# A change to a kernel

A Trainium2 kernel in raw Bass. Each change is traced through the code before it is run; then its result is given, and at the end why.

## The inputs

From the reference program:

~~~python
D_MODEL = 1024
BATCH = 1
SEQ = 512
DEPTH = 1
NSA_HEADS = 16
NSA_KV_GROUPS = 2
NSA_HEADS_PER_GROUP = NSA_HEADS // NSA_KV_GROUPS
NSA_HEAD_DIM = 64
CMP_BLOCK = 32
CMP_STRIDE = 16
CMP_HIDDEN = 256
SLC_BLOCK = 64
SLC_TOPN = 16
WINDOW = 512
Q_BLOCK = 128
ROPE_THETA = 500000.0
ROPE_DIM = NSA_HEAD_DIM // 4
FORCED_SCORE = 1.0e4
RET_HEADS = 8
RET_KEY_DIM = 64
RET_VAL_DIM = 128
RET_CHUNK = 128
RET_ROPE_THETA = 10000.0
D_FF = 2816
EPS = 1e-6
GN_EPS = 1e-5
NEG_INF = -1e30
NSA_Q_W = NSA_HEADS * NSA_HEAD_DIM
NSA_KV_W = NSA_KV_GROUPS * NSA_HEAD_DIM
NSA_GATE_W = 3 * NSA_HEADS
RET_QK_W = RET_HEADS * RET_KEY_DIM
RET_V_W = RET_HEADS * RET_VAL_DIM
IN_WIDTHS = (NSA_Q_W, NSA_KV_W, NSA_KV_W, NSA_KV_W, NSA_KV_W, NSA_KV_W, NSA_KV_W,
             NSA_GATE_W, RET_QK_W, RET_QK_W, RET_V_W, RET_V_W, 2 * D_MODEL)
D_IN = sum(IN_WIDTHS)
CHUNK = 64
D_MIX = D_MODEL
DIFF_HEADS = 4
DIFF_QK_DIM = 64
DIFF_V_DIM = 2 * DIFF_QK_DIM
DIFF_WIDTH = DIFF_HEADS * DIFF_V_DIM
def setup_inputs(seed=0):
    out = dict(first_inputs(seed))
    for name, value in second_inputs(seed + 1).items():
        if name != "x":
            out[name + "_2"] = value
    return out
def setup_inputs(seed=0):
    import zlib
    import numpy as np
    out = dict(_drawn_inputs(seed))
    spreads = {}
    factors = {'ffn1_norm': 5.458,
     'mix_norm': 4.074,
     'cmp_pos_emb': 3.727,
     'ret_gn_gain': 8.0,
     'ffn2_norm': 7.522,
     'final_norm': 2.933,
     'rel_bias_2': 3.162,
     'ada_b_2': 4.879,
     'norm_g_2': 3.673,
     'diff_q_norm_2': 8.0,
     'diff_k_norm_2': 8.0,
     'diff_lambda_2': 5.944,
     'diff_sub_norm_2': 4.576,
     'mla_q_a_norm_2': 8.0,
     'mla_kv_a_norm_2': 8.0,
     'w_uq_2': 3.551,
     'w_uk_2': 3.914,
     'mla_q_norm_2': 8.0,
     'mla_k_norm_2': 8.0}
    for name, (base, spread) in spreads.items():
        noise = np.random.default_rng([zlib.crc32(name.encode()), seed]).standard_normal(out[name].shape)
        drawn = base * np.exp(spread * noise) if base else spread * noise
        out[name] = __import__('jax').numpy.asarray(drawn.astype(out[name].dtype))
    for name, factor in factors.items():
        out[name] = (out[name] * factor).astype(out[name].dtype)
    return out
~~~

## The kernel

This version passes the check below. Parts that the changes do not touch are left out, as marked.

~~~python
from contextlib import ExitStack
import math
import numpy as np
import concourse.bass as bass
from concourse import mybir
F32 = mybir.dt.float32
F32R = mybir.dt.float32r
BF16 = mybir.dt.bfloat16
I32 = mybir.dt.int32
ALU = mybir.AluOpType
ACT = mybir.ActivationFunctionType
AX = mybir.AxisListType.X
P = 128
S = 512
# ... lines 15 to 51 left out
G_DQ, G_DK, G_SUB, G_QA, G_KVA, G_QN, G_QP, G_KN, G_KP, G_LAM = 48, 49, 50, 51, 53, 54, 55, 56, 57, 58
# ... lines 53 to 81 left out
        seen = np.zeros((P, NCP), np.float32)
# ... lines 83 to 97 left out
def build(nc, A, out):
    ctx = ExitStack()
    with ctx:
        ctx.enter_context(nc.allow_non_contiguous_dma(reason="short vectors of one number a feature"))
        names = {}
        def sem(name):
            if name not in names:
                names[name] = ctx.enter_context(nc.semaphore(name))
            return names[name]
        base = [16512]
        def at(name, shape, dt, offset=None):
# ... lines 109 to 115 left out
        col = at("col", [P, G_END], F32)
# ... lines 117 to 228 left out
        ckr = at("ckr", [P, 2, S], F32, ARENA + 44 * KB)
        c_hi = at("c_hi", [P, 3, S], F32R, ARENA + 48 * KB)
        c_lo = at("c_lo", [P, 3, S], F32R, ARENA + 54 * KB)
        qm = at("qm", [P, 6, S], F32, ARENA + 60 * KB)
        kn = at("kn", [P, 4, S], F32, ARENA + 72 * KB)
# ... lines 234 to 248 left out
        mod_dram = nc.dram_tensor("mod_scratch", [3 * D], F32, kind="Internal").ap()
        bias_dram = nc.dram_tensor("bias_scratch", [4, S, S], F32, kind="Internal").ap()
        bank = [ctx.enter_context(nc.psum_tensor(f"bank{i}", [P, S], F32)) for i in range(4)]
# ... lines 252 to 257 left out
        first_slab, first_acc = {}, {}
# ... lines 259 to 261 left out
        def stage(name, items, accs):
            first_slab[name] = len(slabs)
            first_acc[name] = n_acc[0]
# ... lines 265 to 313 left out
        stage("zg", [cols_slab(wz, (Z_G + c, Z_G + c + 256)) for c in (512, 768, 0, 256)], 8)
# ... lines 315 to 318 left out
        spare = (first_slab["zg"] + 1) % 2
        WH, WL = -32 + 8 * spare, -16 + 8 * spare
        part = lambda name, kb, dt=F32R: at(name, [P, S], dt, ARENA + kb * KB)[:, :]
        q_hi = [part(f"q_hi{h}", kb) for h, kb in enumerate((24, 40, WH, WL))]
        k_hi = [part(f"k_hi{h}", kb) for h, kb in enumerate((26, 42, WH + 2, WL + 2))]
        q_rope = [part(f"q_rope{h}", kb) for h, kb in enumerate((28, 44, WH + 4, WL + 4))]
        kp_hi = [part(f"kp_hi{h}", kb) for h, kb in enumerate((30, 56, WH + 6, WL + 6))]
        KP_AT = (48, 50, 58, 94)
        kp = [part(f"kp{h}", kb, F32) for h, kb in enumerate(KP_AT)]
        kp_lo = [part(f"kp_lo{h}", kb) for h, kb in enumerate(KP_AT)]
        q_lo = at("q_lo", [P, 4, S], F32R, ARENA + 60 * KB)
        k_lo = at("k_lo", [P, 4, S], F32R, ARENA + 72 * KB)
        acc_after = []
        for i, name in enumerate(names_in_order):
            s1 = first_slab[names_in_order[i + 1]] if i + 1 < len(names_in_order) else len(slabs)
            a1 = first_acc[names_in_order[i + 1]] if i + 1 < len(names_in_order) else n_acc[0]
            ns = s1 - first_slab[name]
            acc_after += [first_acc[name] + (a1 - first_acc[name]) // ns * (j + 1) for j in range(ns)]
# ... lines 337 to 345 left out
        acc_full, acc_free = sem("acc_full"), sem("acc_free")
# ... lines 347 to 352 left out
        VECS = [(g, rows_of(v)) for g, v in (
# ... lines 354 to 356 left out
            (G_QN, A["mla_q_norm_2"][0, 0:128]), (G_KN, A["mla_k_norm_2"][0, 0:128]))]
        VECS += [(G_GN, A["ret_gn_gain"][0]), (G_LAM + 4, rows_of(A["mla_q_a_norm_2"][0]))]
        HALF_VECS = [(G_DQ, row_of(A["diff_q_norm_2"][0])), (G_DK, row_of(A["diff_k_norm_2"][0])),
                     (G_QP, row_of(A["mla_q_norm_2"][0, 128:192])), (G_KP, row_of(A["mla_k_norm_2"][0, 128:192])),
# ... lines 361 to 387 left out
        def _(sp):
# ... lines 389 to 394 left out
            count = {}
            early, late = {}, {}
            for i in range(10):
                src = qT[:, i, :] if i < 8 else kv_s[:, i - 8, :]
                tile = i if i < 8 else i + 2
                (late if tile % 2 else early).setdefault(first_slab["qk"] + tile // 2, []).append((src, 8, first_acc["qk"] + tile + 1))
            for i in range(8):
                (late if i % 2 else early).setdefault(first_slab["rqk"] + i // 2, []).append(((rq, rk)[i // 4][:, i % 4, :], 32, first_acc["rqk"] + i + 1))
            late[first_slab["cq"] + 1] = [(ckr[:, 1, :], 32, first_acc["cq"] + 4)]
            late[first_slab["uq"]] = [(qm[:, j, :], 32, first_acc["uq"] + j + 1) for j in (4, 5)]
            def swap_halves(src, half, evacuated):
                r = count.get("swaps", 0)
                count["swaps"] = r + 1
                sp.wait_ge(acc_free, evacuated)
# ... lines 409 to 415 left out
            for s, (parts, kt, w) in enumerate(slabs):
# ... lines 417 to 443 left out
                if s == first_slab["qk"] + 1:
                    sp.wait_ge(acc_full, first_acc["qk"])
# ... lines 446 to 457 left out
                if s == first_slab["zg"] + 1:
# ... lines 459 to 479 left out
                if s == first_slab["zg"] + 2:
# ... lines 481 to 490 left out
                if s == first_slab["ffn2_up0"] + 2:
                    sp.wait_ge(acc_full, first_acc["ffn2_up0"])
# ... lines 493 to 499 left out
            sp.wait_ge(sem("out_stored"), 32 * NT)
        @block.gpsimd
        def _(pool):
            def weigh(u):
                hp, t, br = UNITS[u]
                pool.wait_ge(sem("sum_ready"), attended(u))
                for i, b in enumerate(branches(br)):
                    p_, g0 = Pm[u % 2][:, 0, span(t, i)], 6 * hp + 1 + b
                    ins = pool.tensor_scalar(p_, p_, mstat[:, u % 2, 8 * i + 6:8 * i + 7], gates[:, t, g0:g0 + 1], ALU.mult, ALU.mult)
                ins.then_inc(sem("p_ready"), 1)
# ... lines 510 to 515 stand in the diff
                pool.wait_ge(sem(f"bias_landed{t}"), 16 * (i // 4 + 1))
                pool.wait_ge(sem("p_ready"), attended(U0 + 13 + i))
                pool.tensor_add(bias[:, t, :], bias[:, t, :], hidden[t]).then_inc(sem("bias_ready"), 1)
        count = {}
        def tick(ins, name):
            ins.then_inc(sem(name), 1)
            count[name] = count.get(name, 0) + 1
            return count[name]
        UNITS2 = [(kind, h, t) for kind in (1, 0) for h in range(4) for t in range(NT)]
        eps_sum = lambda v: col[:, G_MOD + v - 16:G_MOD + v - 15]
# ... lines 526 to 536 stand in the diff
            def split_next():
                s = slab_at[0]
                if s >= len(slabs):
                    return
                slab_at[0] += 1
                act.wait_ge(s_raw[s % 2], landed[s])
                if s >= 2:
                    act.wait_ge(acc_full, acc_after[s - 2])
                n = slabs[s][1] * slabs[s][2]
                act.activation(w_hi[s % 2][:, 0:n], w_raw[s % 2][:, 0:n], ACT.Copy).then_inc(s_hi, 1)
            def each_slab(name, tile_work, per_slab, first=0):
                a = first_acc[name]
# ... lines 549 to 556 left out
            def square(n, k):
                act.wait_ge(acc_free, first_acc[(None, "ffn1_down1", "wout", "ffn2_down1")[n]] + k + 1)
# ... lines 559 to 565 left out
                if n == 3:
                    act.activation(xg[:, k, :], x[:, k, :], ACT.Copy, scale=col[:, G_OUT + k:G_OUT + k + 1]).then_inc(sem("xg_ready"), 1)
            def high(n, k):
                act.wait_ge(acc_free, first_acc[("xT", "ffn1_down1", "wout")[n]] + k + 1)
                g = (G_F1, G_MIX, G_F2)[n] + k
                act.activation(h_hi[:, k, :], x[:, k, :], ACT.Copy, scale=col[:, g:g + 1]).then_inc(sem("h_hi_ready"), 1)
# ... lines 572 to 596 left out
            def split_h():
                for k in range(KD):
                    act.wait_ge(sem("hn_ready"), k + 1)
                    act.activation(h_hi[:, k, :], hn[k % 4][:, :], ACT.Copy).then_inc(sem("h_hi_ready"), 1)
                    if k == 3:
                        split_next()
            def norm_square(src):
                q = count.get("ssq", 0)
# ... lines 605 to 616 left out
            act.activation(xstat[:, 2, 0:1], col[:, G_EPS:G_EPS + 1], ACT.Copy)
# ... lines 618 to 622 left out
            for k in range(4, KD):
                act.wait_ge(sem("x_full"), k - 3)
                act.activation(h_hi[:, k, :], bank[k][:, :], ACT.Copy, scale=col[:, G_F1 + k:G_F1 + k + 1]).then_inc(sem("h_hi_ready"), 1)
# ... lines 626 to 634 left out
            def ffn(f, n):
                def gate(i, a):
                    if f == "ffn2" and a < first_acc["ffn2_down0"]:
                        prepare(i)
                    if i % 2 == 0:
                        m = count.get("act_gate", 0)
                        act.wait_ge(acc_free, a + 1)
                        tick(act.activation(silu[m % 2][:, :], silu[m % 2][:, :], ACT.Silu), "act_gate")
                for half in range(2):
                    each_slab(f"{f}_up{half}", gate, 2, 1 - half)
                    if f == "ffn2" and half:
                        for i in range(KD):
                            split_next()
                            tile_done(n)(i, first_acc["ffn2_down1"] + i)
# ... lines 649 to 675 left out
            def vg(i, a):
                act.wait_ge(sem("rst_ready"), 1)
                act.wait_ge(acc_full, a + 1)
# ... lines 679 to 693 left out
            def evac(u, n, maps):
# ... lines 695 to 697 left out
                act.activation(PTm[u % 2][:, 0:maps, 0:n], turned[:, 0:maps, 0:n], ACT.Copy).then_inc(sem("pt_evac"), 1)
# ... lines 699 to 706 left out
            def evac1(u):
# ... lines 708 to 712 left out
                act.activation(pTc[:, t, :, :].rearrange("p j q -> p (j q)"), bank[4][:, :], ACT.Copy).then_inc(sem("pt_evac"), 1)
# ... lines 714 to 722 left out
            def pair_moments(p):
# ... lines 724 to 726 left out
                for h in (2 * p, 2 * p + 1):
                    act.activation(ro[:, h, :], bank[6 + h % 2][:, :], ACT.Copy).then_inc(sem("r_o"), 1)
            def value_rows(i, a):
                s, t = i // 4, i % 4
                act.wait_ge(acc_full, a + 1)
                act.wait_ge(acc_free, a)
                if s:
                    act.wait_ge(sem("rv_ready"), i - 3)
                for e in range(4):
                    ins = act.activation(rv[:, t, s * 512 + e * P:s * 512 + e * P + P], bank[a % 4][:, e * P:e * P + P], ACT.Copy,
                                         scale=col[:, G_RST + t:G_RST + t + 1], accum_out=rsum[:, t, e:e + 1])
                ins.then_inc(acc_free, 1)
# ... lines 739 to 741 left out
            def rg(i, a):
                if i < 3:
                    pair_moments(1 + i)
                if i:
                    act.wait_ge(acc_free, a)
# ... lines 747 to 751 left out
            rg(RH, first_acc["merge"])
            def merge(i, a):
                if i % 2 == 0:
                    j = i // 2
                    act.wait_ge(acc_free, a + 1)
# ... lines 757 to 763 left out
            def bias_out(t):
# ... lines 765 to 767 left out
                act.activation(bout[t % 2][:, :], bank[6 + t % 2][:, :], ACT.Copy, scale=1.0 / SCALE).then_inc(sem("bias_out"), 1)
# ... lines 769 to 782 left out
            def latent_squares(i, a):
                if i == 0:
                    act.wait_ge(acc_free, cq0 + 3)
                    norm_square(cqt[:, 0, :])
                    norm_square(ckr[:, 0, :])
# ... lines 788 to 794 left out
                if i == 4:
                    act.wait_ge(acc_free, dq0 + 4)
# ... lines 797 to 799 left out
            def key_squares(i, a):
                if i == 0:
                    act.wait_ge(acc_free, dq0 + 6)
                    for j in range(2):
                        norm_square(dk[:, j, :])
                    norm_square(ckr[:, 1, :])
                    signs_to(29)
            def query_squares(i, a):
                if i == 0:
                    act.wait_ge(acc_free, uq0 + 4)
                    for h in (0, 2, 1, 3):
                        norm_square(qm[:, h, :])
                    signs_to(32)
            def rest_squares(i, a):
                if i == 0:
                    bias_out(14)
                    bias_out(15)
                    act.wait_ge(acc_free, dkb0 + 2)
                    for j in range(2, 4):
                        norm_square(dk[:, j, :])
                    act.wait_ge(sem("rope_done"), 22)
                    for j in range(4, 6):
                        norm_square(qm[:, j, :])
                if i == 7:
# ... lines 824 to 837 stand in the diff
                    act.wait_ge(sem("rst_ready"), 2)
                if i == 7:
                    exps(U0, 1, S, 1, -1.0)
                act.wait_ge(acc_full, a + 1)
                act.wait_ge(acc_free, a)
                s, t = i // 4, i % 4
                act.activation(dv[:, t, s * 256:(s + 1) * 256], bank[a % 4][:, 0:256], ACT.Copy, scale=col[:, G_RST + t:G_RST + t + 1]).then_inc(acc_free, 1)
                if i == 4:
# ... lines 846 to 852 stand in the diff
            each_slab("uq", key_squares, 6)
            each_slab("dkb", query_squares, 2)
            each_slab("ukv", rest_squares, 8)
            each_slab("dv", diff_values, 4)
            def head_out(i):
                act.wait_ge(sem("pv_done"), attended(U0 - 1) + 4 * i + 4)
                act.activation((latent_out + diff_out)[i], bank[6 + i % 2][:, :], ACT.Copy).then_inc(sem("o_free"), 1)
            for v in range(len(UNITS2)):
# ... lines 861 to 869 stand in the diff
            act.wait_ge(sem("o_free"), 16)
            for h in range(4):
                norm_square(diff_out[h])
            def zg(i, a):
                if i == 0:
                    act.wait_ge(sem("eps_in"), 1)
                    norm_sqrt(26, 2, slice(0, P), 1.0 / 128, 0.0)
                act.wait_ge(acc_free, a + 1)
                act.activation(gate_out[i % 2][:, :], gate_out[i % 2][:, :], ACT.Silu).then_inc(sem("zg_ready"), 1)
                for b in range(2 * i, min(2 * i + 2, N_ROWS)):
                    dst = osb[:, b // 2, b % 2 * 512:b % 2 * 512 + 512]
                    act.wait_ge(sem("row_full"), b + 1)
                    act.activation(dst, row_bank(b)[:, :], ACT.Copy).then_inc(sem("row_out"), 1)
            each_slab("zg", zg, 2)
            each_slab("wout2", nothing, 2)
        @block.tensor
        def _(pe):
# ... lines 887 to 892 left out
            def open_acc():
                a = acc_at[0]
                if a >= 4:
                    pe.wait_ge(acc_free, a - 3)
                return bank[a % 4]
            def close_acc(ins):
                ins.then_inc(acc_full, 1)
# ... lines 900 to 916 left out
            def first_tiles(wh, wl, places, src, ready, between=None):
                o = [open_acc()]
                a = acc_at[0] + 1
                pe.wait_ge(acc_free, a - 3)
# ... lines 921 to 943 left out
                if n:
                    pe.wait_ge(sem("nstd"), n)
                pe.matmul(bank[5][:, :], ones, (sqsum_w if n == 2 else sqsum)[:, :], start=True, stop=True).then_inc(sem("nmm"), 1)
            def norm_sum(weights, quarter, start, stop, again=False):
                q = count.get("smm", 0)
                pe.wait_ge(sem("ssq"), q + 1)
                r = slice(32 * quarter, 32 * quarter + 32)
                ins = pe.matmul(bank[5][r, :], weights, nsq[q % 4][:, :], start=start, stop=stop)
                if not again:
                    tick(ins, "smm")
# ... lines 954 to 963 stand in the diff
                    tick(pe.matmul(wide_bank(j)[:, :], pick[:, c:c + 1].to_broadcast([P, P]), rs_rows[quarter // 2][:, :], start=True, stop=True), "wide_full")
                    return
                for i in range(2):
                    c = 32 * quarter + row + i
                    ins = pe.matmul(wide_bank(j)[64 * i:64 * i + 64, :], ident[r, c:c + 1].to_broadcast([32, 64]), rs[r, :], start=True, stop=True)
                tick(ins, "wide_full")
            pe.wait_ge(sem("ident_landed"), 16)
            pe.wait_ge(sem("f1_landed"), 16)
            pe.transpose(bank[6][:, 0:KD], vrow[G_F1:G_F1 + KD, :], ident[0:KD, 0:KD]).then_inc(sem("cols_full"), 1)
            for k in range(KD):
# ... lines 974 to 984 left out
            def opening_tiles():
# ... lines 986 to 989 left out
                for i in range(2):
                    pe.wait_ge(acc_free, acc_at[0] + i - 3)
# ... lines 992 to 1067 left out
            for half in range(2):
                wh, wl = use_slab()
                for t in range(NT):
                    if half == 0:
                        pe.wait_ge(acc_free, a0 + t - 3)
# ... lines 1073 to 1164 left out
            pe.wait_ge(acc_free, first_acc["rqk"])
# ... lines 1166 to 1219 left out
            for half in range(2):
                a0 = acc_at[0]
                for part in range(2):
                    wh, wl = use_slab()
                    for t in range(NT):
                        if part == 0:
                            pe.wait_ge(acc_free, a0 + t - 3)
                        tokens = slice(t * P, (t + 1) * P)
                        for k in range(4):
                            ins = mm3(bank[(a0 + t) % 4][:, :], (h_hi[:, 4 * part + k, tokens], h_lo[:, 4 * part + k, tokens]),
                                      (wh[:, k, :], wl[:, k, :]), part + k == 0, part * k == 3)
                        if part:
                            close_acc(ins)
                        if half:
                            r_step(4 * part + t)
# ... lines 1235 to 1279 left out
            def bias_four():
# ... lines 1281 to 1283 left out
                for _ in range(4):
# ... lines 1285 to 1291 left out
                    if g % 4 == 3:
                        for part in range(3):
                            for q in range(4):
                                b = i - 3 + q
                                ins = pe.matmul(bank[6 + t % 2][32 * q:32 * q + 32, :], step_w[3 * (b % 2) + part][:, 16 - 16 * second:48 - 16 * second],
                                                step_of(b)[:, :], start=second + part == 0, stop=second == 1 and part == 2)
                                if part == 2:
                                    ins.then_inc(sem("bmm"), 1)
            slot_at = [0]
            def beside():
                slot = slot_at[0]
                slot_at[0] += 1
                if slot == 4:
# ... lines 1305 to 1307 left out
                for _ in range(FOURS.get(slot, 0) - 1):
                    bias_four()
                if slot in (6, 7, 8):
                    widen(1, slot // 8, 0)
                if slot == 9:
                    for j in range(4):
                        norm_sum(sum_pair(0), j, True, False)
                if slot == 13:
# ... lines 1316 to 1319 left out
                if slot == 17:
                    for h in (0, 2, 1, 3):
                        norm_sum(sum_row(4 + h % 2), h // 2, False, False)
                if slot == 21:
                    for j in range(2, 4):
                        norm_sum(sum_pair(1), j, False, False)
                    for i in range(2):
                        norm_sum(sum_pair(2), i, False, True)
                    pe.wait_ge(sem("rs_ready"), 4)
                    pe.wait_ge(sem("wide_used"), 3)
                    for t in range(NT):
                        ins = pe.matmul(bank[4][:, t:t + 1], rsx[0:1, t * P:(t + 1) * P], ones[0:1, 0:1], start=True, stop=True)
                    ins.then_inc(sem("rst_full"), 1)
                if slot == 25:
                    for h in (0, 2, 1, 3):
# ... lines 1335 to 1346 stand in the diff
                    pe.wait_ge(sem("pick_spread"), 2)
                pe.wait_ge(sem("wide_used"), n)
                both = pick_wide[:, quarter % 2, 2 * (j % 2):2 * (j % 2) + 2, :].rearrange("p r n -> p (r n)")
                tick(pe.matmul(wide_bank(n)[:, :], both, rs_rows[quarter // 2][:, :], start=True, stop=True), "wide_full")
            between = lambda: bias_four if FOURS.get(slot_at[0], 0) else None
            bias_four()
            bias_four()
            big_norm(3)
            bias_four()
            bias_four()
            for s in range(5):
# ... lines 1358 to 1375 left out
            wh, wl = use_slab()
            cc = (c_hi[:, 2:3, :], c_lo[:, 2:3, :])
            for j in range(4):
                feature_tile(wh, wl, 0, 1, slice(j * P, (j + 1) * P), cc)
                beside()
            for t in range(NT):
                token_tile(wh, wl, 1, cc, t, 512, 1)
                beside()
            def scores2(v):
                kind, h, t = UNITS2[v]
                u, q = U0 + v, slice(UNITS2[v][2] * P, UNITS2[v][2] * P + P)
# ... lines 1387 to 1394 stand in the diff
                if kind == 0:
                    for i in range(2):
                        r = slice(64 * i, 64 * i + 64)
                        ins = pe.matmul(b[i][:, :], dq[r, h, q], dk[r, h, :], start=True, stop=True)
                else:
                    pe.matmul(b[0][:, :], q_hi[h][:, q], k_hi[h], start=True, stop=False)
                    pe.matmul(b[0][:, :], q_hi[h][:, q], k_lo[:, h, :], start=False, stop=False)
                    pe.matmul(b[0][:, :], q_lo[:, h, q], k_hi[h], start=False, stop=False)
                    pe.matmul(b[0][:, :], q_rope[h][:, q], kp_hi[h], start=False, stop=False)
                    ins = pe.matmul(b[0][:, :], q_rope[h][:, q], kp_lo[h], start=False, stop=True)
                ins.then_inc(sem("s_full"), 1)
            def values2(v):
                kind, h, t = UNITS2[v]
                u, i = U0 + v, v // 4
                pe.wait_ge(sem("pt_evac"), u + 1)
                if t == 0:
                    pe.wait_ge(sem("o_free"), 8 + i - 1)
                o = bank[6 + i % 2][:, t * P:(t + 1) * P]
                for b in range(NT):
                    ins = pe.matmul(o, (dv, vm)[kind][:, b, h * P:(h + 1) * P], PTm[u % 2][:, 0, b * P:(b + 1) * P], start=b == 0, stop=b == NT - 1)
                ins.then_inc(sem("pv_done"), 1)
            for s in range(2):
                wh, wl = use_slab()
                for t in range(NT):
                    if (s, t) == (1, NT - 1):
# ... lines 1420 to 1426 stand in the diff
                    scores2(v + 2)
# ... lines 1428 to 1433 stand in the diff
            pe.wait_ge(sem("pt_evac"), U0 + len(UNITS2))
            def token_rows(b):
                if b >= 2:
                    pe.wait_ge(sem("row_out"), b - 1)
                for m in range(4):
                    o = row_bank(b)[:, m * P:(m + 1) * P]
                    ins = pe.transpose(o, x[:, 4 * (b % 2) + m, b // 2 * P:(b // 2 + 1) * P], ident)
                ins.then_inc(sem("row_full"), 1)
            for i in range(KD):
                if i % 2 == 0:
# ... lines 1444 to 1454 left out
                if i == 2:
                    pe.wait_ge(sem("sstd"), 4)
                    widen(3, 0, 0)
                    widen(3, 1, 0)
                if i in (4, 5):
                    widen(3, i - 2, 0)
                for b in range(2 * i, min(2 * i + 2, N_ROWS)):
                    token_rows(b)
            for half in range(2):
                a0 = acc_at[0]
                for part in range(2):
                    wh, wl = use_slab()
                    for t in range(NT):
                        if part == 0:
                            pe.wait_ge(acc_free, a0 + t - 3)
                        if (half, part, t) == (0, 0, 0):
                            pe.wait_ge(sem("z_ready"), 4)
                        tokens = slice(t * P, (t + 1) * P)
                        for k in range(4):
                            m = Z_ORDER[4 * part + k]
                            if (half, part, t) == (0, 1, 0):
                                pe.wait_ge(sem("z_ready"), 5 + k)
                            ins = mm3(bank[(a0 + t) % 4][:, :], (z_hi[:, m, tokens], z_lo[:, m, tokens]), (wh[:, k, :], wl[:, k, :]),
                                      part == 0 and k == 0, part == 1 and k == 3)
                        if part:
                            close_acc(ins)
        @block.vector
        def _(dve):
            def done(ins, name="dve_seq"):
                dve.wait_ge(sem(name), tick(ins, name))
            acc_at = [0]
            def take():
                a = acc_at[0]
                acc_at[0] += 1
                dve.wait_ge(acc_full, a + 1)
                return bank[a % 4]
            def free(ins, n=1):
                ins.then_inc(acc_free, n)
            freed = lambda: dve.wait_ge(acc_free, acc_at[0])
            low_at = [0]
            def weights_low(quarter=None):
# ... lines 1496 to 1500 left out
                if quarter is not None and quarter < 3:
                    own = slice(quarter * n // 4, (quarter + 1) * n // 4)
                    dve.tensor_sub(w_lo[s % 2][:, own], w_raw[s % 2][:, own], w_hi[s % 2][:, own])
                    return
                low_at[0] += 1
                if quarter is not None:
                    own = slice(3 * n // 4, n)
                    dve.tensor_sub(w_lo[s % 2][:, own], w_raw[s % 2][:, own], w_hi[s % 2][:, own]).then_inc(s_lo, 1)
# ... lines 1509 to 1514 left out
            def scale_rows(dst, t, n):
                free(dve.tensor_scalar(dst, take()[:, 0:n], col[:, G_RST + t:G_RST + t + 1], None, ALU.mult))
            def low(n, k):
                g = (G_F1, G_MIX, G_F2)[n] + k
                dve.wait_ge(sem("h_hi_ready"), n * KD + k + 1)
                tick(dve.scalar_tensor_tensor(h_lo[:, k, :], x[:, k, :], col[:, g:g + 1], h_hi[:, k, :], ALU.mult, ALU.subtract), "h_ready")
            def add_square(n, k):
                s_, t_ = (sq_w, sqsum_w) if n == 2 else (sq, sqsum)
                dve.wait_ge(sem("dve_seq"), count.get("dve_seq", 0))
# ... lines 1524 to 1540 left out
            def final_tile(k):
                done(dve.scalar_tensor_tensor(x[:, k, :], x[:, k, :], col[:, G_FIN + k:G_FIN + k + 1], rsf[:, :], ALU.mult, ALU.mult))
# ... lines 1543 to 1545 left out
            def final_norm():
# ... lines 1547 to 1550 left out
                for k in range(KD):
# ... lines 1552 to 1554 left out
                    tick(dve.scalar_tensor_tensor(hn[k % 4][:, :], std[:, :], col[:, G_MOD + k:G_MOD + k + 1], xg[:, k, :], ALU.mult, ALU.add), "hn_ready")
# ... lines 1556 to 1564 left out
            def rope(src, cos, sin, dsts):
                r = swap_of(count.get("rope_done", 0))
                other = swap_buf(r)[:, :]
                done(dve.tensor_mul(tmp[:, :], src, cos))
                dve.wait_ge(sem(f"swap_landed{r % 2}"), 64 * (r // 2 + 1))
                done(dve.tensor_mul(other, other, sin))
                for i, (dst, q) in enumerate(dsts):
                    ins = dve.tensor_add(dst, tmp[q[0]:q[1], :], other[q[0]:q[1]])
# ... lines 1573 to 1586 left out
            def scaled(dst, src, g, name="dve_seq"):
                j = count.get("wide_used", 0)
                dve.wait_ge(sem("wide_full"), j + 1)
                done(dve.scalar_tensor_tensor(dst, src, col[:, g:g + 1], wide_bank(j)[:, :], ALU.mult, ALU.mult), "wide_used")
            def split_latent(k):
                scaled(tmp[:, :], cqt[:, k, :] if k < 2 else ckr[:, 0, :], G_QA + k)
# ... lines 1593 to 1606 left out
            for k in range(4, KD):
                dve.wait_ge(sem("h_hi_ready"), k + 1)
                tick(dve.scalar_tensor_tensor(h_lo[:, k, :], bank[k][:, :], col[:, G_F1 + k:G_F1 + k + 1], h_hi[:, k, :], ALU.mult, ALU.subtract), "h_ready")
# ... lines 1610 to 1619 left out
            def modulate(i):
# ... lines 1621 to 1624 left out
                if i >= 2:
                    dve.wait_ge(sem("ada_used"), i - 1)
                    tick(dve.scalar_tensor_tensor(half, ada_w[i % 3][:, :], sc_f[:, i // 2:i // 2 + 1], half, ALU.mult, ALU.add), "ada_used")
                else:
                    tick(dve.tensor_scalar(half, ada_w[i % 3][:, :], sc_f[:, 0:1], None, ALU.mult), "ada_used")
            def prepare(m):
# ... lines 1631 to 1644 left out
                if m == 2:
                    a0, a1, a2, a3 = (z[:, :] for z in ang)
                    done(dve.tensor_scalar(a0, posb, cst[:, C_MISC + 1:C_MISC + 2], None, ALU.mult))
                    done(dve.tensor_scalar(a1, a0, 1.0 / (2 * math.pi), None, ALU.mult))
                    done(dve.tensor_scalar(a1, a1, 12582912.0, None, ALU.add))
                    done(dve.tensor_scalar(a1, a1, 12582912.0, None, ALU.subtract))
                    for part in TURN:
                        done(dve.scalar_tensor_tensor(a0, a1, -part, a0, ALU.mult, ALU.add))
                    done(dve.tensor_scalar(a1, a0, math.pi / 2, None, ALU.add))
                    done(dve.tensor_scalar(a2, a1, math.pi, -2 * math.pi, ALU.is_gt, ALU.mult))
# ... lines 1655 to 1662 left out
                if m == 4:
                    dve.wait_ge(sem("dcol_full"), 1)
                    done(dve.tensor_copy(dcol[:, :], bank[4][:, 0:4]))
                    done(dve.tensor_scalar(dsig[:, :], bank[4][:, 0:4], 0.5, None, ALU.mult))
                    for q in range(4):
                        r = slice(32 * q, 32 * q + 1)
                        done(dve.scalar_tensor_tensor(dsig[r, :], bank[4][r, 4:8], 0.5, dsig[r, :], ALU.mult, ALU.add))
                    done(dve.memset(wf[:, :], 0.0))
                    done(dve.memset(wsig[:, :], 0.0))
                    done(dve.tensor_scalar(tsig[:, :], thr[:, :], -1.0, 0.5, ALU.mult, ALU.add))
# ... lines 1673 to 1687 left out
                if m == 5:
# ... lines 1689 to 1691 left out
                    done(dve.tensor_scalar(col[:, G_SUB:G_SUB + 1], col[:, G_SUB:G_SUB + 1], 1.0 - LAM_INIT, None, ALU.mult))
# ... lines 1693 to 1703 left out
            def ffn(f, n):
                for half in range(2):
                    for m in range(HALF_F):
                        i = count.get("hid_ready", 0)
# ... lines 1708 to 1726 left out
                    for m in range(KD):
                        free(dve.scalar_tensor_tensor(x[:, m, :], take()[:, :], 0.5, x[:, m, :], ALU.mult, ALU.add))
# ... lines 1729 to 1748 left out
            for j in range(12):
# ... lines 1750 to 1756 left out
                if j == 5:
                    dve.wait_ge(sem("mod_full"), 1)
                    done(dve.tensor_add(col[:, G_MOD:G_MOD + 16], bank[7][:, 32:48], col[:, G_ADAB:G_ADAB + 16]))
                    done(dve.scalar_tensor_tensor(col[:, G_MOD + 8:G_MOD + 16], col[:, G_MOD + 8:G_MOD + 16], 1.0, col[:, G_N2:G_N2 + 8], ALU.add, ALU.mult), "mod_ready")
# ... lines 1761 to 1791 left out
            def gelu_in():
# ... lines 1793 to 1795 left out
                done(dve.tensor_scalar(gl[0][:, :], gl[0][:, :], 0.044715, 1.0, ALU.mult, ALU.add))
                done(dve.tensor_mul(gl[0][:, :], gl[0][:, :], hid[:, :]), "gelu_in")
            def gelu_out():
                dve.wait_ge(sem("gelu_tanh"), 1)
                done(dve.scalar_tensor_tensor(hid[:, :], gl[1][:, :], 1.0, hid[:, :], ALU.add, ALU.mult), "hid_cmp_ready")
            def hidden_rows():
                dve.wait_ge(sem("hidT_full"), 1)
                for i in range(2):
                    turned = bank[7][:, 256:512].rearrange("p (c i g n) -> p c i g n", c=2, i=2, g=2)[:, :, i, :, 0:NCMP]
                    done(dve.tensor_scalar(hidT[:, :, i, :, 0:NCMP], turned, 0.5, None, ALU.mult), "dve_seq" if i else "hidT_ready")
# ... lines 1806 to 1877 left out
            def weigh_second(u):
                hp, t, br = UNITS[u]
                dve.wait_ge(sem("sum_ready"), attended(u))
                for i, b in enumerate(branches(br)):
                    p_, g1 = Pm[u % 2][:, 1, span(t, i)], 6 * hp + 4 + b
                    ins = dve.tensor_scalar(p_, p_, mstat[:, u % 2, 8 * i + 7:8 * i + 8], gates[:, t, g1:g1 + 1], ALU.mult, ALU.mult)
# ... lines 1884 to 1887 left out
            for u in range(U0):
# ... lines 1889 to 1905 left out
                elif u - 3 in FULL_AT and FULL_AT[u - 3]:
# ... lines 1907 to 1909 left out
                elif u - 4 in FULL_AT and FULL_AT[u - 4]:
# ... lines 1911 to 1936 left out
            def centre(i):
# ... lines 1938 to 1941 left out
                tick(dve.scalar_tensor_tensor(v, rsum[:, t, :].unsqueeze(2).to_broadcast([P, 4, P]), -1.0 / P, v, ALU.mult, ALU.add), "rv_ready")
# ... lines 1943 to 1965 left out
            def spread_scale(half):
                dve.wait_ge(sem("r_wide"), half + 1)
                for q in range(4):
                    h = 4 * half + q
                    dve.wait_ge(sem("r_o"), h + 1)
                    done(dve.scalar_tensor_tensor(ro[:, h, :], ro[:, h, :], col[:, G_GN + h:G_GN + h + 1], bank[4 + q][:, :], ALU.mult, ALU.mult), "r_scaled")
# ... lines 1972 to 2023 left out
            def spread(what, i):
                if what == "k":
                    j = count.get("wide_used", 0)
                    dve.wait_ge(sem("wide_full"), j + 1)
                    done(dve.scalar_tensor_tensor(kp[i], ckr[:, 1, :], col[:, G_KP:G_KP + 1], wide_bank(j)[:, :], ALU.mult, ALU.mult))
                    scaled(kn[:, i, :], kn[:, i, :], G_KN)
                elif what == "q":
                    scaled(qm[:, i, :], qm[:, i, :], G_QN)
                else:
                    scaled(qm[:, 4 + i, :], qm[:, 4 + i, :], G_QP)
            def low_part(h, i):
                own, other = (slice(64 * e, 64 * e + 64) for e in (h % 2, 1 - h % 2))
                dve.wait_ge(sem("head_hi"), 4 * h + i + 1)
                if i == 0:
                    ins = dve.tensor_sub(q_lo[:, h, :], qm[:, h, :], q_hi[h])
                elif i == 1:
                    ins = dve.tensor_sub(k_lo[:, h, :], kn[:, h, :], k_hi[h])
                elif i == 2:
                    ins = dve.tensor_sub(q_rope[h][other, :], qm[own, 4 + h // 2, :], q_rope[h][own, :])
                else:
                    ins = dve.tensor_sub(kp_lo[h], kp[h], kp_hi[h])
                tick(ins, "head_split")
            def evacuate(dst, t=None):
                slot = slot_at[0]
                slot_at[0] += 1
                for _ in range(STEPS_BEFORE.get(slot, 0)):
# ... lines 2050 to 2052 left out
                elif slot < 10 or slot in (16, 17):
# ... lines 2054 to 2058 left out
                if slot == 3:
                    dve.wait_ge(sem("nstd"), 4)
                    done(dve.reciprocal(rsf[:, :], rsf[:, :]))
                if slot == 4:
                    rope(ckr[:, 1, :], cosM, sinM, [(ckr[:, 1, :], (0, P))])
                if slot == 5:
                    inverse(2)
                if 6 <= slot < 9:
                    split_latent(slot - 6)
                if slot in (9, 15):
                    final_tile(0 if slot == 9 else 6)
                    final_tile(1 if slot == 9 else 7)
                if 10 <= slot < 14:
                    final_tile(slot - 8)
                if slot in (16, 17):
                    rope(qm[:, slot - 12, :], cosM, sinM, [(qm[:, slot - 12, :], (0, P))])
                if slot == 21:
                    dve.wait_ge(sem("rst_full"), 2)
                    done(dve.tensor_copy(col[:, G_RST:G_RST + NT], bank[4][:, 0:NT]), "rst_ready")
                if slot == 26:
                    inverse(3)
                if slot == 27:
# ... lines 2081 to 2087 stand in the diff
                    for i in range(4):
                        low_part(slot - 30, i)
                for _ in range(STEPS_BEHIND.get(slot, 0)):
                    steps_two()
                if slot in (1, 3, 5, 7, 9, 15, 17, 25):
                    weights_low()
            dve.wait_ge(sem("trig_ready"), 1)
            dve.wait_ge(acc_full, cq0)
            for j in range(2):
                evacuate(cqt[:, j, :])
            for j in range(2):
                evacuate(ckr[:, j, :])
            for j in range(6):
                evacuate((dq, dk)[j // 4][:, j % 4, :])
            for j in range(6):
                evacuate(qm[:, j, :])
# ... lines 2104 to 2106 left out
            for j in range(4):
                evacuate(kn[:, j, :])
# ... lines 2109 to 2113 left out
            def peaks2(v):
                kind, h, t = UNITS2[v]
                u = U0 + v
                if kind == 0:
                    dve.wait_ge(sem("bias_ready"), v - 15)
                add = hidden[t] if kind else bias[:, t, :]
                dve.wait_ge(sem("s_full"), u + 1)
                ins = neg_scores(u, 0, S, add, (SCALE, MLA_SCALE)[kind])
                if UNITS2[v - 1][0] == 0 and v >= 16:
                    lam_sums(v - 1)
                if kind == 0:
                    ins = neg_scores(u, 1, S, add, SCALE)
                tick(ins, "nm_ready")
            def lam_sums(v):
# ... lines 2128 to 2130 left out
                done(dve.reciprocal(mstat[:, u % 2, 6:7], mstat[:, u % 2, 5:6]))
                tick(dve.tensor_scalar(mstat[:, u % 2, 7:8], mstat[:, u % 2, 6:7], sum0, neglam, ALU.mult, ALU.mult), "sum_ready")
                tick(dve.tensor_scalar(eps_sum(v), sum0, P * EPS, sum0, ALU.mult, ALU.mult), "dve_seq")
            def weigh2(v):
                kind = UNITS2[v][0]
                u = U0 + v
                p0 = Pm[u % 2][:, 0, :]
                if kind == 0:
                    dve.wait_ge(sem("sum_ready"), attended(u))
                    tick(dve.scalar_tensor_tensor(p0, Pm[u % 2][:, 1, :], mstat[:, u % 2, 7:8], p0, ALU.mult, ALU.add), "p_ready")
                    return
# ... lines 2142 to 2148 stand in the diff
                if 9 <= v <= 16:
                    d = (dq, dk)[(v - 1) % 2][:, (v - 1) // 2 - 4, :]
                    scaled(d, d, (G_DQ, G_DK)[(v - 1) % 2])
                if v + 2 < len(UNITS2):
# ... lines 2153 to 2160 stand in the diff
                if 8 <= v < 12:
                    weights_low(v - 8)
            weights_low()
            scale_tile(gate_out[0][:, :])
            inverse(4)
            for i, m in enumerate(Z_ORDER):
                if 3 <= i < 7:
                    scaled(diff_out[i - 3], diff_out[i - 3], G_SUB)
                if i + 1 < KD:
                    scale_tile(gate_out[(i + 1) % 2][:, :])
# ... lines 2171 to 2198 left out
def kernel(**inputs):
# ... lines 2200 to 2204 left out
    aps = {n: nc.dram_tensor(f"in_{n}", a.shape, mybir.dt.from_np(a.dtype), kind="ExternalInput").ap() for n, a in arrays.items()}
    out = nc.dram_tensor("out", [1, S, D], F32, kind="ExternalOutput").ap()
# ... lines 2207 to 2209 left out
~~~

## The check

Each version is built for the chip and then run in the instruction-level simulator with its race detector on. The run must end, and the outputs must be finite and agree with the reference within bounds. A version can fail by a data race, a semaphore race, a deadlock, NaN or inf, wrong values, a read of memory that it has not written, or a refusal by the build. The simulator fills memory that was never written with NaN and refuses most reads of bytes that still belong to an earlier tile.

## Change 1, to the kernel above

~~~diff
--- before.py
+++ after.py
@@ -510,6 +510,23 @@
             for u in range(U0):
                 if UNITS[u][0] is not None:
                     weigh(u)
+            def low_part(h, i):
+                own, other = (slice(64 * e, 64 * e + 64) for e in (h % 2, 1 - h % 2))
+                pool.wait_ge(sem("head_hi"), 4 * h + i + 1)
+                if 4 * h + i > 8:
+                    pool.wait_ge(sem("late_split"), 4 * h + i - 8)
+                if i == 0:
+                    ins = pool.tensor_sub(q_lo[:, h, :], qm[:, h, :], q_hi[h])
+                elif i == 1:
+                    ins = pool.tensor_sub(k_lo[:, h, :], kn[:, h, :], k_hi[h])
+                elif i == 2:
+                    ins = pool.tensor_sub(q_rope[h][other, :], qm[own, 4 + h // 2, :], q_rope[h][own, :])
+                else:
+                    ins = pool.tensor_sub(kp_lo[h], kp[h], kp_hi[h])
+                ins.then_inc(sem("late_split"), 1)
+            for h in (2, 3):
+                for i in range(4):
+                    low_part(h, i)
             pool.wait_ge(sem("hidden_ready"), 1)
             for i in range(16):
                 t = i % 4
@@ -526,11 +543,11 @@
         cq0, dq0, uq0, dkb0, ukv0 = (first_acc[n] for n in ("cq", "dqa", "uq", "dkb", "ukv"))
         FIRST_FOURS = 4
         FOURS = {2: 3, 3: 2, 4: 3, 5: 2, 6: 3, 7: 3, 8: 2, 9: 3, 10: 1, 16: 3, 17: 3}
-        WIDE = [("q", 0), ("k", 0), ("qp", 0), ("q", 1), ("k", 1), ("q", 2), ("k", 2), ("qp", 1), ("q", 3), ("k", 3)]
+        WIDE = [("q", 0), ("k", 0), ("qp", 0), ("q", 1), ("k", 1), ("qp", 1), ("q", 2), ("k", 2)]
         sum_row = lambda r: cst[:, C_Z1 + 31 - r:C_Z1 + 63 - r]
         sum_pair = lambda r: cst[:, C_Z2 + 30 - 2 * r:C_Z2 + 62 - 2 * r]
         sum_rope = cst[:, C_ZK - 4:C_ZK + 28]
-        wide_bank = lambda n: bank[4] if n < 3 else bank[6 + (n - 3) % 2] if n < 13 else bank[5] if n < 21 else bank[4 + (n - 21) % 2]
+        wide_bank = lambda n: bank[4] if n < 3 else bank[6 + (n - 3) % 2] if n < 11 else bank[5 - 2 * (n - 11)] if n < 13 else bank[5] if n < 21 else bank[4 + (n - 21) % 2]
         @block.scalar
         def _(act):
             slab_at = [0]
@@ -824,14 +841,18 @@
                     act.wait_ge(acc_free, ukv0 + 4)
                     for h in (0, 2, 1, 3):
                         norm_square(kn[:, h, :])
-            def high_parts(h):
-                e, done_wide = h % 2, (5, 8, 10, 13)[h]
-                own = slice(64 * e, 64 * e + 64)
-                act.wait_ge(sem("wide_used"), max(done_wide, 6 if h == 0 else 11 if h == 2 else 0))
-                act.activation(q_hi[h], qm[:, h, :], ACT.Copy).then_inc(sem("head_hi"), 1)
-                act.activation(k_hi[h], kn[:, h, :], ACT.Copy).then_inc(sem("head_hi"), 1)
-                act.activation(q_rope[h][own, :], qm[own, 4 + h // 2, :], ACT.Copy).then_inc(sem("head_hi"), 1)
-                act.activation(kp_hi[h], kp[h], ACT.Copy).then_inc(sem("head_hi"), 1)
+            def high_part(h, i):
+                own = slice(64 * (h % 2), 64 * (h % 2) + 64)
+                act.wait_ge(sem("wide_used"), (6, 9, 11, 13)[h])
+                if i == 0:
+                    ins = act.activation(q_hi[h], qm[:, h, :], ACT.Copy)
+                elif i == 1:
+                    ins = act.activation(k_hi[h], kn[:, h, :], ACT.Copy)
+                elif i == 2:
+                    ins = act.activation(q_rope[h][own, :], qm[own, 4 + h // 2, :], ACT.Copy)
+                else:
+                    ins = act.activation(kp_hi[h], kp[h], ACT.Copy)
+                ins.then_inc(sem("head_hi"), 1)
             def diff_values(i, a):
                 if i == 0:
                     norm_sqrt(22, 1, slice(0, P), col[:, G_ADAB:G_ADAB + 1])
@@ -846,7 +867,11 @@
                     for b in range(2):
                         act.wait_ge(sem(f"bias_stored{b}"), 128)
                 if i in (4, 5):
-                    high_parts(i - 4)
+                    for part in range(4):
+                        high_part(i - 4, part)
+                if i == 7:
+                    high_part(2, 0)
+                    high_part(2, 1)
             signs_to(7)
             each_slab("cq", latent, 2, 1)
             each_slab("dqa", latent_squares, 2)
@@ -861,9 +886,10 @@
                 if v + 1 < len(UNITS2):
                     exps(U0 + 1 + v, 1, S, 2 - UNITS2[v + 1][0], -1.0)
                 evac(U0 + v, S, 1)
-                if v in (0, 2):
-                    act.wait_ge(acc_full, first_acc["zg"])
-                    high_parts(2 + v // 2)
+                if v < 2:
+                    high_part(2, 2 + v)
+                if 4 <= v < 8:
+                    high_part(3, v - 4)
                 if v >= 5 and v % 4 == 1:
                     head_out(v // 4 - 1)
             head_out(7)
@@ -954,10 +980,10 @@
             def widen(batch, quarter, row, n=1):
                 j = count.get("wide_full", 0)
                 pe.wait_ge(sem("srs"), batch)
-                if j in (1, 2) or 13 <= j < 21:
+                if j in (1, 2):
                     pe.wait_ge(sem("wide_used"), j)
                 elif j >= 3:
-                    pe.wait_ge(sem("wide_used"), 3 if j < 5 else 21 if 21 <= j < 23 else j - 1)
+                    pe.wait_ge(sem("wide_used"), 3 if j < 5 else 11 if 11 <= j < 13 else 21 if 21 <= j < 23 else j - 1)
                 r = slice(32 * quarter, 32 * quarter + 32)
                 if n == 1:
                     c = 32 * (quarter % 2) + row
@@ -1335,12 +1361,14 @@
                         norm_sum(sum_row(4 + h % 2), 2 + h // 2, False, h % 2 == 1)
                 if slot == 28:
                     pe.wait_ge(sem("bias_out"), 16)
-                if 28 <= slot < 33:
+                if 28 <= slot < 32:
                     for what, i in WIDE[2 * slot - 56:2 * slot - 54]:
-                        if what == "qp":
-                            widen(2, i, 4, 2)
-                        else:
-                            widen(2, (0, 2)[what == "k"] + i // 2, 4 + i % 2)
+                        widen_head(what, i)
+            def widen_head(what, i):
+                if what == "qp":
+                    widen(2, i, 4, 2)
+                else:
+                    widen(2, (0, 2)[what == "k"] + i // 2, 4 + i % 2)
             def widen_diff(j):
                 n, quarter = count["wide_full"], j // 2
                 if j == 0:
@@ -1387,8 +1415,10 @@
                 pe.wait_ge(sem("p_exp"), u - 1)
                 if v == 0:
                     pe.wait_ge(acc_free, first_acc["zg"] - 3)
-                if t == 0 and kind:
+                if t == 0 and kind and h < 2:
                     pe.wait_ge(sem("head_split"), 4 * h + 4)
+                elif t == 0 and kind:
+                    pe.wait_ge(sem("late_split"), 4 * h - 4)
                 elif t == 0:
                     pe.wait_ge(sem("wide_used"), 15 + 2 * h)
                 b = score_bank(u)
@@ -1420,7 +1450,7 @@
                         scores2(0)
                     token_tile(wh, wl, KD, (h_hi, h_lo), t, 256)
                     beside()
-            pe.wait_ge(acc_free, first_acc["zg"])
+            pe.wait_ge(acc_free, first_acc["zg"] - 1)
             scores2(1)
             for v in range(len(UNITS2)):
                 if v + 2 < len(UNITS2):
@@ -1428,6 +1458,9 @@
                 turn(U0 + v, NT, 1)
                 if v:
                     values2(v - 1)
+                if v == 1:
+                    widen_head("q", 3)
+                    widen_head("k", 3)
                 if 8 <= v < 16:
                     widen_diff(v - 8)
             values2(len(UNITS2) - 1)
@@ -2081,7 +2114,7 @@
                     dve.wait_ge(sem("sign_ready"), 64)
                     for t in range(NT):
                         done(dve.tensor_scalar(hidden[t], posb, lim[:, t:t + 1], NEG, ALU.is_ge, ALU.mult), "hidden_ready" if t == 3 else "dve_seq")
-                if 28 <= slot < 33:
+                if 28 <= slot < 31:
                     for what, i in WIDE[2 * slot - 56:2 * slot - 54]:
                         spread(what, i)
                 if slot in (30, 31):
@@ -2142,7 +2175,17 @@
                 sums(u, 1)
                 dve.wait_ge(sem("sum_ready"), attended(u))
                 tick(dve.tensor_scalar(p0, p0, mstat[:, u % 2, 6:7], None, ALU.mult), "p_ready")
+            def third_query():
+                scaled(qm[:, 3, :], qm[:, 3, :], G_QN)
+            def third_rope():
+                j = count["wide_used"]
+                dve.wait_ge(sem("wide_full"), j + 1)
+                done(dve.scalar_tensor_tensor(kp[3], ckr[:, 1, :], col[:, G_KP:G_KP + 1], wide_bank(j)[:, :], ALU.mult, ALU.mult))
+            def third_key():
+                scaled(kn[:, 3, :], kn[:, 3, :], G_KN)
             peaks2(0)
+            spread("q", 2)
+            spread("k", 2)
             peaks2(1)
             for v in range(len(UNITS2)):
                 weigh2(v)
@@ -2153,8 +2196,8 @@
                     peaks2(v + 2)
                 elif v + 1 < len(UNITS2):
                     lam_sums(v + 1)
-                if v < 8:
-                    low_part(2 + v // 4, v % 4)
+                if 1 <= v < 4:
+                    (third_query, third_rope, third_key)[v - 1]()
                 if v == 7:
                     for i in range(2):
                         done(dve.tensor_copy(pick_wide[:, i, :, :], pick[:, 32 * i:32 * i + 4].unsqueeze(2).to_broadcast([P, 4, 64])), "pick_spread")
~~~

### Trace

1. Hunks in order.
- Pool: new `low_part` for heads 2, 3; writes `q_lo`, `k_lo`, `q_rope`, `kp_lo`; waits `head_hi`, new semaphore `late_split`.
- `WIDE` shrinks to 8 entries, reordered; `wide_bank` gives bank[5] for n=11, bank[3] for n=12.
- ACT: `high_parts` becomes `high_part(h, i)`, waits `wide_used` (6, 9, 11, 13).
- ACT `diff_values`: at i==7, `high_part(2, 0)`, `high_part(2, 1)`.
- ACT loop: remaining parts spread over v; the wait `acc_full >= first_acc["zg"]` is removed.
- PE `widen`: `wide_used` thresholds change.
- PE `beside`: slots 28..31; new `widen_head`.
- PE `scores2`: heads 2, 3 wait `late_split`.
- PE: `acc_free` wait before `scores2(1)` lowered by 1.
- PE loop: `widen_head("q", 3)`, `("k", 3)` at v==1.
- DVE: spreads in slots 28..30 only; q2, k2 after `peaks2(0)`; `third_*` at v=1..3; `low_part` for heads 2, 3 leaves DVE.

2. Numbering. Slabs cq, dqa, uq, dkb, ukv give 4+6+6+2+8 = 26 slots if dqa is the six `(dq, dk)` evacuations, so the dv tiles i=0..7 are slots 26..33. This matches the constants: `inverse(3)` at 26, `weights_low` at 25. Write z = `first_acc["zg"]`; dv tile i is accumulator z-8+i. Widenings: j=0..2 are slots 6..8; j=3 q0, 4 k0, 5 qp0, 6 q1, 7 k1, 8 qp1, 9 q2, 10 k2, 11 q3, 12 k3; 13..20 `widen_diff`.

3. `wide_used` thresholds of `high_part`. Head 0 needs j=3,4,5: 6. Head 1 needs j=6,7 and qp0: 8, waits 9. Head 2 needs j=9,10,8: 11. Head 3 needs j=11,12: 13. Each `scaled` ticks `wide_used` on its writing instruction, and the `kp[i]` write is finished through `done` before it. All four are met correctly.

4. Deadlock at ACT i==7? `high_part(2, 0)` waits `wide_used >= 11`, after ACT freed the last tile (`acc_free` = z). DVE reaches `spread("q", 2)` after `peaks2(0)`, which needs `s_full` U0+1 from `scores2(0)`, issued before the last token tile and waiting `head_split >= 4` (DVE slot 30) and `acc_free >= z-3`. Widen j=9 (slot 31) waits `wide_used >= 8`, j=10 waits 9; DVE slot 30 delivers both. ACT's `exps(U0, ...)` at i==7 needs `peaks2(0)` only. The chain runs forward, no cycle.

5. Head 3 chain. PE at v==1 waits `wide_used >= 11`, met before `peaks2(1)`. DVE v=1 `third_query` waits `wide_full >= 12`, after `weigh2(1)` and `peaks2(3)`; PE issues `scores2(3)` before the widening. v=2 `third_rope` has j=12, no `wide_used` tick; v=3 `third_key` ticks 13. ACT `high_part(3, 0)` at v=4 is then free. `scores2(8)` (PE v=6) waits `late_split >= 4`, needing `head_hi >= 12`, given at ACT v=1. `scores2(12)` (PE v=10) waits 8, needing 16 at ACT v=7. Pool self-waits: 4h+i = 9 waits 1, 15 waits 7, each the previous instruction. No stall found.

6. Banks 6, 7 against `values2`. `values2(0)` writes bank[6] at PE v==1. Readers j=9 (bank[6]) and j=10 (bank[7]) end at `wide_used` 11, but `values2(0)` comes before the widen wait. It follows `scores2(3)` waiting `p_exp >= U0+2`, i.e. `exps(U0+1)`, which ACT issues after `high_part(2, 0)` waited for 11. Closed by that wait. `widen_diff` keeps its own `wide_used >= n` wait, so j=13 into bank[5] follows the reader of j=11.

7. Bank 3 for j=12. `score_bank` is left out; whether a latent score occupies bank[3] or bank[5] is not visible. The last dv tile uses bank[(z-1)%4]; its ACT evacuation precedes `high_part(2, 0)` and `exps(U0+1)` on ACT, and PE waits `p_exp` of the latter before v==1's widening. The lowered wait z-1 leaves only that last bank open for `scores2(1)`; the deciding line is again `score_bank`.

8. The removed ACT wait. Heads 2, 3 sit at `WH = -32 + 8*spare` and `WL = -16 + 8*spare` KB relative to `ARENA`, with `spare = (first_slab["zg"] + 1) % 2`. The parity indexing and the names match `w_hi[s % 2]`, `w_lo[s % 2]`; their allocation is left out. The dv stage has two slabs, `first_slab["zg"]-2` and `-1`; the second has parity `spare`. PE reads it as `wh, wl` in tiles i=4..7. The old wait `acc_full >= z` guarded these bytes. In `diff_values` i=7, a = z-1 and `act.wait_ge(acc_full, a + 1)` is the same value, earlier in ACT's stream than every `high_part(2, ·)` and `(3, ·)`. Closed. Pool's writes to `q_rope[2]`, `q_rope[3]` follow `head_hi`, hence the same wait.

9. `kp[2]`, `kp[3]` at 58 and 94 KB: DVE writes, ACT reads under `wide_used`, Pool overwrites as `kp_lo` after `head_hi` 12 and 16. `q_lo` aliases `qm` (60 KB), `k_lo` aliases `kn` (72 KB), in place; ACT's read is ordered by `head_hi >= 4h+i+1`. `qm[:, 5, :]` (70..72 KB) lies beyond `q_lo` (60..68 KB). DVE's write reaches Pool through ACT's wait on `wide_used`. Ordered.

10. Pool i==2: `tensor_sub(q_rope[h][other, :], qm[own, ...], q_rope[h][own, :])`. Both inputs start at the same partition (0 for h=2, 64 for h=3); the output starts 64 partitions away. All operands are SBUF, so the PSUM ban of the Trainium skill ("GPSIMD Engine Reference") is respected. The same page says that for `tensor_tensor` each core works on its own 16 partitions; reading 0..63 while writing 64..127 strains that on silicon. Whether the build refuses it, or a float32r output on Pool, the Trainium skill does not say. This stays an open possibility of refusal, not a shown fault. Cross-core reads between Pool instructions are covered by the `late_split` self-waits; the first `low_part` touches no `Pm` bytes of `weigh`.

11. Removed DVE `low_part(2 + v//4, ·)`: its waits on `head_hi` 9..16 and its `head_split` ticks go. PE no longer waits `head_split` above 8. Did DVE's `head_hi` waits order later DVE writes? `weights_low(v - 8)` at v=8..11 writes `w_lo[s % 2]`; the next slab is `first_slab["zg"]`, parity opposite to `spare`. The final `weights_low()` hits `spare` after the loop, when all latent scores were consumed through `s_full`. `diff_out`/`latent_out` placements are left out; `head_out(0)` at v=5 now runs before `high_part(3, 2..3)` and Pool's `low_part(3, 2..3)`, which read `qm[:, 5]` and `kp[3]`. Overlap cannot be judged from printed lines.

12. Pool bias loop now starts after `late_split` 8 (about ACT v=7). Its first `p_ready` wait is for unit U0+13, later than that, and `peaks2(16)` needs `bias_ready >= 1` only at DVE v=14. No delay cycle. `late_split` has one incrementing engine, so no wait can be met two ways.

13. Weighing. No printed line shows a deadlock, a semaphore ambiguity or an unordered access. Remaining possibilities, in order of meeting: a build refusal of the partition-shifting Pool subtraction; a PSUM conflict on bank[3] or bank[5] depending on `score_bank`. The riskiest access that can be traced is ACT writing `q_hi[2]` into the last dv weight slab, closed by `act.wait_ge(acc_full, a + 1)` at i=7. The forecast is a pass, with moderate confidence.

Verdict before the run: it passes the check (chance of passing: 62 in 100).

### Result

The version passed the check. It also gave the right result on a Trainium2 chip.

## Why change 1 passed

A near version failed with a data race:

~~~text
RaceCondition: Serialization hazard (Pool instruction with Q7 core 4 writing SBUF partitions 64-79 then Pool instruction with Q7 core 0 writing SBUF partitions 64-79): the earlier instruction is Pool instruction #71 and engine Pool is only synchronized with Pool instructions through #69 when the current instruction issues; two Q7 cores both reading, or both writing, the same 16 SBUF partitions at the same time can corrupt data and hang the Pool engine (seen on trn2 hardware). Make the Pool engine wait for the earlier instruction's completion before it issues the current one.
Earlier instruction:
[cut]
~~~

From that version to this one:

~~~diff
--- before.py
+++ after.py
@@ -514,4 +514,6 @@
                 own, other = (slice(64 * e, 64 * e + 64) for e in (h % 2, 1 - h % 2))
                 pool.wait_ge(sem("head_hi"), 4 * h + i + 1)
+                if 4 * h + i > 8:
+                    pool.wait_ge(sem("late_split"), 4 * h + i - 8)
                 if i == 0:
                     ins = pool.tensor_sub(q_lo[:, h, :], qm[:, h, :], q_hi[h])
~~~

The exposed place is the new Pool `low_part`, eight `tensor_sub` instructions in a row. With `i == 2` the output `q_rope[h][other, :]` lies 64 partitions from the inputs. For h=2 it reads 0..63 and writes 64..127, which fits the message: Q7 core 0 writing partitions 64-79. The instruction before it, `pool.tensor_sub(k_lo[:, h, :], kn[:, h, :], k_hi[h])`, writes those partitions from core 4. This is likely the pair; the message gives only #71 and #69.

The wait on `head_hi` orders Pool behind ScalarE and what ScalarE had waited for, not behind the `tensor_sub` just before it. The deciding rule comes from the message: two Q7 cores must not both read, or both write, the same 16 partitions at once, even in different tensors. The Trainium skill ("GPSIMD Engine Reference") supplies the premise, that consecutive Pool instructions are no barrier between cores.

`pool.wait_ge(sem("late_split"), 4 * h + i - 8)` closes it: index 10 waits for 2, the completion of index 9, and indices 9 to 15 wait for 1 to 7. Index 8 is unshifted. On DVE the same subtraction involves no Q7 cores. The unguarded version on a chip: not run.

The trace in hindsight. The forecast was right. Step 10 decided it by crediting the `late_split` self-waits, counted correctly in step 5, though it named the hazard as "Cross-core reads"; the message reports two cores writing partitions 64-79. Step 13 named the `q_hi[2]` write as riskiest, while the near version broke at the Pool sequence. Step 10 is false where it says that reading 0..63 while writing 64..127 strains the 16-partition rule, since the Q7 cores are counted from the operand's start partition; The result settles the doubts about a refusal of the partition-shifting subtraction and of a float32r output on Pool: both built, and the chip gave the right result. The detector reported no conflict on bank[3] or bank[5]. Step 2 guessed the slot split; steps 7, 8 and 11 rested on left-out lines (`score_bank`, the weight slab allocation, `diff_out` and `latent_out`).

To carry over. When an elementwise instruction whose output starts on other partitions than its inputs moves to GpSimd, check that it waits for the completion of the Pool instruction before it and that the next one waits for it, even where the tensors differ. A wait on another engine's semaphore orders the Q7 cores only if that engine had waited, itself or through other engines, for a signal that covers the earlier Pool instruction.
